# A change to a kernel

A Trainium2 kernel in raw Bass. Each change is traced through the code before it is run; then its result is given, and at the end why.

## The inputs

From the reference program:

~~~python
D_MODEL = 1024
BATCH = 1
SEQ = 256
DEPTH = 1
NSA_WIDTH = D_MODEL // 2
POOL_WIDTH = D_MODEL // 4
SGU_WIDTH = D_MODEL // 4
MIX_WIDTH = NSA_WIDTH + POOL_WIDTH + SGU_WIDTH
NSA_HEADS = 8
NSA_KV_GROUPS = 2
HEADS_PER_GROUP = NSA_HEADS // NSA_KV_GROUPS
HEAD_DIM = NSA_WIDTH // NSA_HEADS
KV_WIDTH = NSA_KV_GROUPS * HEAD_DIM
GATE_WIDTH = NSA_HEADS * 3
CMP_STRIDE = 16
CMP_LEN = 2 * CMP_STRIDE
CMP_HIDDEN = 2 * HEAD_DIM
SEL_BLOCK = 64
SEL_TOPK = 16
N_LOCAL_SEL = 2
SEL_RATIO = SEL_BLOCK // CMP_STRIDE
SEL_AGG = (1.0, 2.0, 2.0, 2.0, 1.0)
FORCE_SCORE = 1e9
WINDOW = 512
Q_BLOCK = 128
REL_BUCKETS = 32
REL_MAX_DIST = 1024
POOL_WINDOWS = (2, 4, 8, 16)
POOL_GROUPS = len(POOL_WINDOWS)
POOL_CH = POOL_WIDTH // POOL_GROUPS
SGU_GROUPS = 4
SGU_CH = SGU_WIDTH // SGU_GROUPS
SGU_CHUNK = 128
IN_WIDTHS = (NSA_WIDTH, KV_WIDTH, KV_WIDTH, KV_WIDTH, KV_WIDTH, KV_WIDTH, KV_WIDTH,
             GATE_WIDTH, POOL_WIDTH, SGU_WIDTH, SGU_WIDTH)
MEM_LEN = 256
def setup_inputs(seed=0):
    out = dict(first_inputs(seed))
    for name, value in second_inputs(seed + 1).items():
        if name != "x":
            out[name + "_2"] = value
    return out
def setup_inputs(seed=0):
    import zlib
    import numpy as np
    out = dict(_drawn_inputs(seed))
    spreads = {}
    factors = {'cmp_b1': 8.0,
     'cmp_b2': 8.0,
     'sgu_norm_b': 8.0,
     'conv_b': 6.794,
     'norm_mix_2': 5.807,
     'gdn_norm_2': 8.0,
     'dsa_q_norm_2': 8.0,
     'dsa_k_norm_2': 8.0,
     'conv_dw_b_2': 8.0,
     'conv_ln_g_2': 64.0,
     'conv_ln_b_2': 43.938,
     'norm_mem_2': 8.0,
     'norm_cross_2': 8.0,
     'xa_q_norm_2': 8.0,
     'xa_k_norm_2': 8.0,
     'norm_mlp_2': 15.185}
    for name, (base, spread) in spreads.items():
        noise = np.random.default_rng([zlib.crc32(name.encode()), seed]).standard_normal(out[name].shape)
        drawn = base * np.exp(spread * noise) if base else spread * noise
        out[name] = __import__('jax').numpy.asarray(drawn.astype(out[name].dtype))
    for name, factor in factors.items():
        out[name] = (out[name] * factor).astype(out[name].dtype)
    return out
~~~

## The kernel

This version passes the check below. Parts that the changes do not touch are left out, as marked.

~~~python
from contextlib import ExitStack
import numpy as np
import concourse.bass as bass
from concourse import mybir
F32 = mybir.dt.float32
F32R = mybir.dt.float32r
ALU = mybir.AluOpType
ACT = mybir.ActivationFunctionType
AX = mybir.AxisListType.X
P = 128
SEQ = 256
TT = SEQ // P
# ... lines 13 to 38 left out
DSA_TOPK = 64
# ... lines 40 to 65 left out
CON, NCON = columns([
# ... lines 67 to 71 left out
CON_FIRST = CON["root_bias"][1]
# ... lines 73 to 122 left out
SPLIT_PRODUCTS = ("mk", "mv", "out", "mq", "wo", "up", "down", "qkv", "z", "out2", "xq", "xwo", "m1", "m2")
SPLIT_STAGES = ("mix", "memkv", "mem", "ffn", "mix2", "cross", "mlp")
MIX_ORDER = (2, 3, 0, 1)
TOPK_ROUNDS = DSA_TOPK // 8
MLP_LAG = 2
MEM_DIM = D // MEM_HEADS
STATS = [(n, t) for n in ("mix", "memkv", "out_post", "mem", "mem2", "wo_post", "ffn", "down_post", "mix2", "cross", "mlp") for t in range(TT)] + [
    ("sgu", t) for t in range(TT)]
NSTAT = len(STATS)
def plan():
# ... lines 133 to 160 left out
    tiles.extend(("up", j) for j in range(FFN_PAIRS))
# ... lines 162 to 194 left out
    units += [("mk", 0), ("mk", 1)] + [("mv", c) for c in range(4)] + [("out", c) for c in MIX_ORDER]
    units += [("mq", 0), ("mk", 2), ("mk", 3)] + [("mq", c) for c in range(1, 4)] + [("wo", c) for c in range(4)]
    units += [("up", 0), ("xk", 0), ("xk", 1)]
    for j in range(FFN_PAIRS + DOWN_LAG):
        if 0 < j < FFN_PAIRS:
            units.append(("up", j))
# ... lines 201 to 212 left out
    for product in ("mv", "o", "out", "wo", "down", "il", "ga", "row_l", "row_d", "ln_mean", "kA", "dl", "vA", "dpT", "out2",
                    "xq_sums", "xwo", "m2"):
        fills += [(product, i) for i in range(1 if product == "ln_mean" else 2 if product in pairs else 4)]
    return tiles, units, fills
def block_kernel(nc, a, out):
    ctx = ExitStack()
    with ctx:
# ... lines 220 to 231 left out
        con = sb("con", [P, NCON])
# ... lines 233 to 247 left out
        def conc(name):
            return con[:, CON[name][0]:CON[name][1]]
# ... lines 250 to 263 left out
        def eps_col(v):
            k = CON["eps"][0] + EPS_VALUES.index(v)
            return con[:, k:k + 1]
# ... lines 267 to 306 left out
        act_parts += [("mix", "wo", c) for c in range(4)] + [("rows", "ffn", t, half) for t in range(TT) for half in range(2)]
# ... lines 308 to 314 left out
        low_drains.update({("mix", "wo", c): lambda c=c: drained(("mo", c)) for c in range(4)})
# ... lines 316 to 320 left out
        def upto(name):
            return sum(u in SPLIT for u in units[:UNIT[name] + 1]) - 1
# ... lines 323 to 335 left out
        first_consts_in = sem("first_consts_in")
# ... lines 337 to 447 left out
        act_s.update({stage: (at_rest[:, 0], at_rest[:, 1]) for stage in
                      ("out", "mem", "wo", "ffn", "out2", "cross", "xwo", "mlp")})
        tail_s = cut_split(24576, 2, 2, 2, SEQ)
        def mix_part(product, p, c):
            if product in ("out", "out2") and c >= 2:
                return tail_s[:, p, c - 2]
            return act_s[product][p][:, 2 * c:2 * c + 2, :]
        slot_of_unit, held_before, in_slot = {}, {}, {}
        phases = ((SPLIT_INPUTS, (None, 20480, 8704, None, 20480, None, 20480)), (("mk", "mv"), (None, 20480)),
                  (("out", "mq", "wo", "up", "down"), (None, 20480, 12288, 8192)),
                  (SPLIT_INPUTS_2 + ("qkv", "z"), (20480, None)),
                  (("out2", "xq", "xwo", "m1", "m2"), (None, 12352, 8192, 20480)))
        for kinds, slots in phases:
            phase_units = [u for u in split_units if (u if isinstance(u, str) else u[0]) in kinds]
            for i, u in enumerate(phase_units):
                at = slots[i % len(slots)]
                slot_of_unit[u] = extra_slot.rearrange("p (s n) -> p s n", s=2) if at is None else cut_split(at, 2, 2048)
# ... lines 465 to 532 left out
        hT_free = {"mix": None, "memkv": full(("gates_parts",)), "mem": acc_filled(("mv", 3)), "mem2": acc_filled(("out", 3)), "ffn": full(("mk", 3)),
# ... lines 534 to 547 left out
        for u in units:
            if u in LAST_OF_UNIT:
                continue
            product = u[0]
            if last_unit[product] == u:
                LAST_OF_UNIT[u] = acc_filled((product, 3))
# ... lines 554 to 565 left out
        def source(u):
# ... lines 567 to 579 left out
            tall = {"mv": "w_mv", "out": "w_out", "wo": "w_mo", "down": "w_down"}
# ... lines 581 to 584 left out
            if kind == "up":
                return (KD, 256), cols(w_up, 256 * i, 256)
            if kind == "qkv":
                return (KD, 256), cols(w_in2, 256 * i, 256)
            if kind == "z":
                return (KD, 256), cols(w_in2, 1536 + 256 * i, 256)
            if kind == "xk":
                return (KD, 256), cols(xa_wkv, 256 * i, 256)
            if kind == "xv":
                return (4, 512), xa_wkv[:, 4 * i:4 * i + 4, 512:1024]
            if kind == "xq":
                return (KD, 256), cols(a["xa_wq"].rearrange("(k p) c -> p k c", p=P), 256 * i, 256)
            if kind == "m1":
                return (KD, 256), cols(a["mlp_w1"].rearrange("(k p) c -> p k c", p=P), 256 * i, 256)
            return (2, D), rows(a[{"out2": "w_out2", "xwo": "xa_wo", "m2": "mlp_w2"}[kind]], i)
        block = ctx.enter_context(nc.Block())
        @block.sync
        def _(sp):
            def load(u):
                i = UNIT[u]
                if i >= RING:
                    held = units[i - RING]
                    sp.wait_ge(*((low_ready, SPLIT[held] + 1) if held in SPLIT else LAST_OF_UNIT[held]))
                shape, src = source(u)
# ... lines 609 to 615 stand in the diff
            sp.dma_start(hots[0:REL_BUCKETS + 1, :], a["hots"]).then_inc(hots_in, 16)
            sp.dma_start(par[:, PAR_FIRST:], a["params"][:, PAR_FIRST:]).then_inc(params_in, 16)
            for u in units[2:4]:
                load(u)
            sp.dma_start(con[:, CON_FIRST:], a["consts"][:, CON_FIRST:]).then_inc(consts_in, 16)
            for u in units[4:]:
                load(u)
            for t in range(TT):
                for half in range(2):
                    sp.wait_ge(*acc_drained(("m2", 2 * t + half)))
                    sp.dma_start(out[P * t:P * t + P, 512 * half:512 * half + 512], x[:, t, 512 * half:512 * half + 512]
                                 ).then_inc(out_done, 16)
            sp.wait_ge(out_done, 16 * 2 * TT)
        @block.gpsimd
        def _(pool):
            chain = [0]
            def link(ins):
                chain[0] += 1
                ins.then_inc(pool_chain, 1)
                pool.wait_ge(pool_chain, chain[0])
            def rstd(name, halves, n=D):
                pool.wait_ge(squares, STATI[name] + 1)
# ... lines 638 to 646 left out
            pool.wait_ge(first_consts_in, 16)
# ... lines 648 to 696 left out
            def conv_taps(first, end):
                for w in range(first, end):
                    term = conv_term[w % 2]
                    link(pool.tensor_scalar(term, y_pad[:, 1, w:w + SEQ], dw[:, 1, w:w + 1], None, ALU.mult))
                    ins = pool.tensor_tensor(conv_y[:, 1, :], conv_y[:, 1, :], term, ALU.add)
                    if w == CONV_TAPS - 1:
                        ins.then_inc(conv_out, 1)
                    else:
                        link(ins)
# ... lines 706 to 709 left out
            conv_taps(1, 18)
            causal_index(0)
            conv_taps(18, 21)
            causal_index(1)
            conv_taps(21, CONV_TAPS)
# ... lines 715 to 748 left out
        def _(act):
# ... lines 750 to 762 left out
                for j, v in enumerate(views):
                    ins = act.activation(spare[:, 0:v.shape[-1]], v, ACT.Square, accum_out=stat(name, j))
                    if j < len(views) - 1:
                        link(ins)
                ins.then_inc(squares, 1)
            def drain(name, dst, src, func=ACT.Copy, **kw):
                act.wait_ge(*full(name))
                return act.activation(dst, src, func, **kw)
            split_done = [0]
            def high_parts(last):
                while split_done[0] < min(last + 1, len(split_units)):
                    i = split_done[0]
                    u = split_units[i]
                    act.wait_ge(*loaded(u))
                    if held_before[u] is not None:
                        act.wait_ge(*LAST_OF_UNIT[held_before[u]])
                    act.activation(slot_of(u)[:, 0, :], weights(u, 2048), ACT.Copy).then_inc(high_ready, 1)
                    split_done[0] += 1
            def high_rows(stage):
                for t in range(TT):
                    for half in range(2):
                        act.wait_ge(*drained(("normT", stage, t, half)))
# ... lines 785 to 790 stand in the diff
            high_parts(upto("q0"))
            high_rows("mix")
            high_parts(upto("kcvc"))
            def halves(name):
                return bank(name)[:, :].rearrange("p (c t) -> p c t", c=2)
            for i in range(2):
                name = (f"q{i}",)
                drain(name, qT[:, 2 * i:2 * i + 2, :], halves(name), scale=DK ** -0.5).then_inc(reader(name), 1)
                high_parts(upto("kskw") + i)
            drain(("kcvc",), kcvcT, halves(("kcvc",))).then_inc(reader(("kcvc",)), 1)
            act.wait_ge(*full(("normT", "mix", 1, 1)))
            act.dma_start(xn[:, :, :], a["mem"].rearrange("(t p) d -> p t d", p=P)).then_inc(mem_in, 16)
            act.wait_ge(*drained(("kcvc",)))
            for g in range(GROUPS):
                src = kcvcT[DK * g:DK * g + DK]
                act.dma_start(pairs[0:DK, :, g, :], src).then_inc(shifted_in, 16)
                act.dma_start(pairs[DK:P, :, g, 0:SEQ - 1], src[:, :, 1:SEQ]).then_inc(shifted_in, 16)
            high_parts(upto("pool"))
            drain(("kskw",), keysT, halves(("kskw",))).then_inc(reader(("kskw",)), 1)
            high_parts(upto("u"))
            drain(("vsvw",), values.rearrange("p j t d -> p t j d"),
                  bank(("vsvw",))[:, :].rearrange("p (t j d) -> p t j d", t=TT, j=2)).then_inc(reader(("vsvw",)), 1)
            drain(("gates_parts",), gate_parts, bank(("gates_parts",))[:, 0:SEQ]).then_inc(reader(("gates_parts",)), 1)
            high_parts(upto("v"))
# ... lines 815 to 821 left out
            high_parts(upto(("mk", 0)))
# ... lines 823 to 832 left out
            high_parts(upto(("mk", 1)))
# ... lines 834 to 844 left out
            for t in range(TT):
# ... lines 846 to 849 left out
                high_parts(upto(("mv", 0)) + t)
                if t == 0:
                    drain_keys(t)
                head_exps(t, HEADS // 2, HEADS)
                act.wait_ge(neg_max, t + 1)
                act.activation(cmp_p[:, t, :, 0:NCMP], cmp_p[:, t, :, 0:NCMP], ACT.Exp).then_inc(exped, 1)
            high_parts(upto(("mv", 3)))
            for t in range(TT):
                for half in range(2):
                    f = ("mv", 2 * t + half)
                    act.wait_ge(*acc_filled(f))
                    act.activation(vm[:, t, 512 * half:512 * half + 512], acc(f)[:, :], ACT.Copy).then_inc(acc_read, 1)
            def high_mix(product, c, src, ready=None):
                if ready is not None:
                    act.wait_ge(*ready)
                act.activation(mix_part(product, 0, c), src, ACT.Copy).then_inc(acts_high, 1)
            high_parts(upto(("out", MIX_ORDER[1])))
            act.wait_ge(mix_tail, 1)
            act.wait_ge(*drained(("pool_out",)))
            for c in MIX_ORDER[:2]:
                high_mix("out", c, mixT[:, 2 * c:2 * c + 2, :])
            for c in MIX_ORDER[2:]:
# ... lines 872 to 881 stand in the diff
                    square((stage, t), [x[:, t, :]])
            post_squares("out", "out_post")
            next_squares("mem", 0)
            drain_keys(2)
            high_rows("mem")
            act.wait_ge(*full(("normT", "mem", 1, 1)))
            act.dma_start(xn[:, :, :], a["mem2"].rearrange("(t p) d -> p t d", p=P)).then_inc(mem2_in, 16)
            drain_keys(3)
            high_parts(upto(("mq", 2)))
            def drain_queries(c):
                drain(("mq", c), qmT[:, 2 * c:2 * c + 2, :], halves(("mq", c)), scale=MEM_DIM ** -0.5).then_inc(reader(("mq", c)), 1)
            for c in range(3):
                if c == 2:
                    high_parts(upto(("wo", 1)))
                drain_queries(c)
                if c == 0:
                    high_parts(upto(("mq", 3)))
                    act.wait_ge(mem2_in, 16)
                    for t in range(TT):
                        square(("mem2", t), [xn[:, t, :]])
                elif c == 1:
                    high_parts(upto(("wo", 0)))
                    for t in range(TT):
                        act.wait_ge(rstd_ready, STATI[("mem2", t)] + 1)
                        act.activation(xn[:, t, :], xn[:, t, :], ACT.Copy, scale=stat(("mem2", t))).then_inc(normed, 1)
            for hp in range(2):
                if hp:
                    high_parts(upto(("wo", 2)))
                    drain_queries(3)
                for t in range(TT):
                    act.wait_ge(neg_max, TT + 2 * hp + t + 1)
                    for j in range(2):
                        h = 2 * hp + j
                        ins = act.activation(mprobs[t][:, h, :], bank(("ms", t, hp))[:, SEQ * j:SEQ * j + SEQ], ACT.Exp,
                                             bias=msoft[:, t, 0, h:h + 1], accum_out=msoft[:, t, 1, h:h + 1])
# ... lines 917 to 924 stand in the diff
            drain_cross_keys(0)
            high_rows("ffn")
            drain_cross_keys(1)
            cw = parc("conv_w").rearrange("p (j g w) -> p j g w", g=2, w=3)
            cb = parc("conv_b").rearrange("p (j g) -> p j g", g=2)
            def last_tap(j):
                name = ("up", j)
                act.wait_ge(*full(name))
                if j >= 3:
                    act.wait_ge(gated, j - 2)
                for g in range(2):
                    ins = act.activation(conv[j % 3][:, g, :], bank(name)[:, SEQ * g:SEQ * g + SEQ], ACT.Identity,
                                         scale=cw[:, j, g, 2:3], bias=cb[:, j, g:g + 1])
                ins.then_inc(tap2, 1)
            def gate_gelu(j):
                act.wait_ge(*drained(("up", j)))
                if j >= 2:
                    act.wait_ge(gated, j - 1)
                act.activation(act_g[j % 2], conv[j % 3][:, 0, :], ACT.Gelu_apprx_tanh).then_inc(gate_act, 1)
            for j in range(FFN_PAIRS + 1):
                if j < FFN_PAIRS:
                    high_parts(min(upto(("up", j)) + ffn_ahead(j), last_down))
                    last_tap(j)
                    high_parts(min(before(("up", j + 1)) + ffn_ahead(j + 1), last_down))
                if j >= 1:
                    gate_gelu(j - 1)
            high_parts(upto("ug0"))
            post_squares("down", "down_post")
# ... lines 953 to 958 left out
            high_parts(upto("ug1"))
            high_parts(upto("cq"))
            drain(("ug1",), gate_s, halves(("ug1",)), ACT.Sigmoid).then_inc(reader(("ug1",)), 1)
            high_parts(upto("ck"))
            drain(("cq",), cqT, halves(("cq",))).then_inc(reader(("cq",)), 1)
            high_parts(upto(("qkv", 0)))
            drain(("ck",), ckvT, bank(("ck",))[:, 0:SEQ])
            act.activation(kidxT, bank(("ck",))[:, SEQ:512], ACT.Copy).then_inc(reader(("ck",)), 1)
            high_parts(upto(("qkv", 1)))
# ... lines 968 to 1002 left out
            high_parts(upto(("qkv", 2)))
# ... lines 1004 to 1017 left out
            for i in range(1, 6):
                if i == 1:
                    gdn_last_tap(1)
                high_parts(upto(("qkv", i)) + 2)
# ... lines 1022 to 1043 left out
            high_parts(upto(("out2", MIX_ORDER[0])))
# ... lines 1045 to 1094 left out
            for n in range(NCHUNK):
# ... lines 1096 to 1098 left out
                if n == 0:
# ... lines 1100 to 1104 left out
                    high_parts(upto(("out2", MIX_ORDER[1])))
                elif n == 2:
                    act.wait_ge(*drained(("ws", NCHUNK - 1)))
                    high_parts(upto(("out2", MIX_ORDER[2])))
# ... lines 1109 to 1113 left out
            high_parts(upto(("out2", MIX_ORDER[3])))
            for c in MIX_ORDER[2:]:
                high_mix("out2", c, mixT[:, 2 * c:2 * c + 2, :], drained(("row_all", "o", c)))
            high_parts(upto(("xq", 1)))
            def squares_of_sum(product, stage):
                for t in range(TT):
                    act.wait_ge(*acc_drained((product, 2 * t + 1)))
# ... lines 1121 to 1124 left out
            high_parts(upto(("xwo", 0)))
# ... lines 1126 to 1145 left out
            high_parts(upto(("m1", 1)))
# ... lines 1147 to 1149 left out
            high_parts(upto(("m1", 2)))
            for j in range(MLP_UNITS):
                high_parts(upto(("m1", j)) + 3)
# ... lines 1153 to 1159 left out
                high_parts(before(("m1", j + 1)) + 3)
            high_parts(len(split_units) - 1)
        @block.vector
        def _(dve):
# ... lines 1164 to 1178 left out
            def norm_by_token_tile(stage):
                to = norm_target.get(stage, hT)
                if hT_free[stage] is not None:
# ... lines 1182 to 1195 left out
            def drain_norm(stage):
                free, to = hT_free[stage], norm_target.get(stage, hT)
                if free is not None:
# ... lines 1199 to 1211 left out
            def low_parts(last):
                while split_done[0] < min(last + 1, len(split_units)):
                    i = split_done[0]
                    dve.wait_ge(high_ready, i + 1)
                    slot = slot_of(split_units[i])
                    dve.tensor_tensor(slot[:, 1, :], weights(split_units[i], 2048), slot[:, 0, :], ALU.subtract
                                      ).then_inc(low_ready, 1)
                    split_done[0] += 1
# ... lines 1220 to 1300 left out
            low_parts(upto(("mv", 0)))
# ... lines 1302 to 1306 left out
            low_parts(upto(("mv", 1)))
            name = ("sgu_out",)
            dve.wait_ge(*full(name))
            for c in range(2):
                ins = dve.tensor_tensor(mixT[:, 6 + c, :].rearrange("p (t i) -> p t i", t=TT),
                                        bank(name)[:, SEQ * c:SEQ * c + SEQ].rearrange("p (t i) -> p t i", t=TT),
                                        parc("sgu_bias")[:, P * c:P * c + P].unsqueeze(1).broadcast_to([P, TT, P]), ALU.add)
            ins.then_inc(reader(name), 1)
            dve.wait_ge(*drained(name))
            dve.wait_ge(*drained(("u",)))
            dve.tensor_tensor(mixT[:, 6:8, :], mixT[:, 6:8, :], uT, ALU.mult).then_inc(mix_tail, 1)
            for t in range(TT):
                dve.wait_ge(exped, (HEADS + 1) * (t + 1))
                den = soft[:, t, 1, :, 0:3]
                link(dve.tensor_reduce(soft[:, t, 1, :, 0], cmp_p[:, t, :, 0:NCMP], AX, ALU.add))
                link(dve.tensor_scalar(den, den, 1.0, None, ALU.max))
                link(dve.reciprocal(den, den))
                link(dve.tensor_tensor(den, den, gates[:, t, :, :], ALU.mult))
                dve.tensor_tensor(cmp_p[:, t, :, 0:NCMP], cmp_p[:, t, :, 0:NCMP],
                                  den[:, :, 0:1].broadcast_to([P, HEADS, NCMP]), ALU.mult).then_inc(weighed, 1)
                for h in range(HEADS):
                    dve.tensor_tensor(probs[t][h], probs[t][h],
# ... lines 1329 to 1335 stand in the diff
                dve.wait_ge(*full(name))
                dve.tensor_copy(cmp_pT[:, :, P * t:P * t + P], bank(name)[:, 0:SEQ].rearrange("p (g t) -> p g t", g=GROUPS)
                                ).then_inc(reader(name), 1)
            def low_mix(product, c, src):
                dve.wait_ge(*high_there(("mix", product, c)))
                return dve.tensor_tensor(mix_part(product, 1, c), src, mix_part(product, 0, c), ALU.subtract)
            for h in range(HEADS):
                if h in (2, 5):
                    low_parts(upto(("out", MIX_ORDER[int(h == 5)])))
                if h in (5, 7):
                    c = MIX_ORDER[int(h == 7)]
                    low_mix("out", c, mixT[:, 2 * c:2 * c + 2, :]).then_inc(acts_low, 1)
                if h == 4:
                    dve.wait_ge(heads_done, 1)
                elif h == 6:
                    dve.wait_ge(*acc_filled(("o", 0)))
                for t in range(TT):
                    name = ("pT", t, h)
                    n = t + 1
                    dve.wait_ge(*full(name))
# ... lines 1356 to 1364 stand in the diff
                        dve.scalar_tensor_tensor(out=xn[:, t, c], in0=acc((product, 2 * t + half))[:, :],
                                                 scalar=stat((stage, t)), in1=post_gain[:, c], op0=ALU.mult,
                                                 op1=ALU.mult).then_inc(acc_read, 1)
                    dve.wait_ge(*acc_drained((product, 2 * t + 1)))
                    dve.tensor_tensor(x[:, t, :], x[:, t, :], xn[:, t, :], ALU.add).then_inc(x_done, 1)
                    dve.wait_ge(x_done, 2 * (n_gain - 1) + t + 1)
            for c in MIX_ORDER[2:]:
                low_mix("out", c, acc(("o", c))[:, :].rearrange("p (c t) -> p c t", c=2)).then_inc(acc_read, 1)
            low_parts(upto(("mq", 1)))
            post_norm("out", "out_post", 1)
            norm_by_token_tile("mem")
            low_parts(upto(("mq", 3)))
            drain_norm("mem2")
            low_parts(upto(("wo", 0)))
            def memory_maxima(hp):
                for t in range(TT):
                    dve.wait_ge(*full(("ms", t, hp)))
                    dve.tensor_reduce(msoft[:, t, 0, 2 * hp:2 * hp + 2],
                                      bank(("ms", t, hp))[:, :].rearrange("p (h s) -> p h s", h=2), AX, ALU.max,
                                      negate=True).then_inc(neg_max, 1)
            def memory_weights(hp):
                for t in range(TT):
                    dve.wait_ge(*drained(("ms", t, hp)))
                    den = msoft[:, t, 1, 2 * hp:2 * hp + 2]
                    link(dve.reciprocal(den, den))
                    dve.tensor_tensor(mprobs[t][:, 2 * hp:2 * hp + 2, :], mprobs[t][:, 2 * hp:2 * hp + 2, :],
                                      den.unsqueeze(2).broadcast_to([P, 2, SEQ]), ALU.mult).then_inc(weighed, 1)
            def memory_turned(t, hp):
                name = ("mpT", t, hp)
                dve.wait_ge(*full(name))
                dve.tensor_copy(mprobsT[:, 2 * hp:2 * hp + 2, :, P * t:P * t + P],
                                bank(name)[:, :].rearrange("p (h s t) -> p h s t", h=2, s=TT)
                                ).then_inc(reader(name), 1)
            def memory_lows(c):
                low_mix("wo", c, bank(("mo", c))[:, :].rearrange("p (c t) -> p c t", c=2)).then_inc(reader(("mo", c)), 1)
            memory_maxima(0)
            memory_weights(0)
            low_parts(upto(("wo", 1)))
            for t in range(TT):
                memory_turned(t, 0)
            memory_maxima(1)
            memory_weights(1)
            memory_lows(0)
            memory_turned(0, 1)
            memory_lows(1)
            memory_turned(1, 1)
# ... lines 1411 to 1418 stand in the diff
                name = ("up", j)
                dve.wait_ge(tap2, j + 1)
                for s in (1, 2):
                    for g in range(2):
                        c = conv[j % 3][:, g, s:SEQ]
                        ins = dve.scalar_tensor_tensor(out=c, in0=bank(name)[:, SEQ * g:SEQ * g + SEQ - s],
                                                       scalar=cw[:, j, g, 2 - s:3 - s], in1=c, op0=ALU.mult, op1=ALU.add)
                    if s == 1:
                        link(ins)
                ins.then_inc(reader(name), 1)
            def gate_times_value(j):
                dve.wait_ge(gate_act, j + 1)
                if j >= 4:
                    dve.wait_ge(unit_spent, SPENT[("down", (j - 4) // 2)])
                dve.tensor_tensor(prod_s[j % 4][:, 0, :], act_g[j % 2], conv[j % 3][:, 1, :], ALU.mult)
                link(dve.tensor_tensor(prod[j % 2], act_g[j % 2], conv[j % 3][:, 1, :], ALU.mult))
                dve.tensor_tensor(prod_s[j % 4][:, 1, :], prod[j % 2], prod_s[j % 4][:, 0, :], ALU.subtract
                                  ).then_inc(gated, 1)
            for j in range(FFN_PAIRS + 1):
                if j < FFN_PAIRS:
                    low_parts(min(upto(("up", j)) + ffn_ahead(j), last_down))
                    taps(j)
                    low_parts(min(before(("up", j + 1)) + ffn_ahead(j + 1), last_down))
# ... lines 1442 to 1444 left out
            post_norm("down", "down_post", 3)
            norm_by_token_tile("mix2")
            low_parts(upto("ug1"))
            link(dve.memset(y_pad[:, :, 0:CONV_TAPS - 1], 0.0))
            low_parts(upto("cq"))
            name = ("ug0",)
            dve.wait_ge(*full(name))
            dve.wait_ge(*drained(("ug1",)))
            dve.tensor_tensor(y_pad[:, :, CONV_TAPS - 1:CONV_TAPS - 1 + SEQ], bank(name)[:, :].rearrange("p (c t) -> p c t", c=2),
                              gate_s, ALU.mult).then_inc(reader(name), 1)
            dw = parc("conv_dw").rearrange("p (c w) -> p c w", c=2)
            dve.wait_ge(*drained(("ug0",)))
            def conv_taps(first, end):
                y = conv_y[:, 0, :]
                for w in range(first, min(end, CONV_TAPS)):
                    src = y_pad[:, 0, w:w + SEQ]
                    if w == 0:
                        ins = dve.tensor_scalar(y, src, dw[:, 0, 0:1], parc("dw_b")[:, 0:1], ALU.mult, ALU.add)
                    else:
                        ins = dve.scalar_tensor_tensor(out=y, in0=src, scalar=dw[:, 0, w:w + 1], in1=y, op0=ALU.mult,
                                                       op1=ALU.add)
                    if w == CONV_TAPS - 1:
# ... lines 1467 to 1475 stand in the diff
            conv_taps(18, 27)
            gconv = parc("gdn_conv").rearrange("p (c w) -> p c w", w=4)
            def gdn_taps(i):
                name = ("qkv", i)
                dve.wait_ge(tap3, i + 1)
                for s in (1, 2, 3):
                    for c in range(2):
                        o = qkv[:, 2 * i + c, s:SEQ]
                        ins = dve.scalar_tensor_tensor(out=o, in0=bank(name)[:, SEQ * c:SEQ * c + SEQ - s],
                                                       scalar=gconv[:, 2 * i + c, 3 - s:4 - s], in1=o, op0=ALU.mult,
                                                       op1=ALU.add)
                    if s < 3:
                        link(ins)
                ins.then_inc(reader(name), 1)
            u_row, ln_row = row_tmp[0:4, 0, :], row_tmp[0:4, 1, :]
            dec, last_less = gate_rows[0:4, 3, :], gate_rows[0:4, 2, :]
            dve.wait_ge(softplus_ln, 1)
            link(dve.scalar_tensor_tensor(out=ln_row, in0=u_row, scalar=0.0, in1=ln_row, op0=ALU.max, op1=ALU.add))
            link(dve.tensor_scalar(ln_row, ln_row, a_rate[0:4, :], -1.0, ALU.mult, ALU.mult))
            link(dve.tensor_tensor_scan(dec, conc("chunk_keep")[0:4, :], ln_row, 0.0, ALU.mult, ALU.add))
            def by_chunk(v):
                return v.rearrange("p (n i) -> p n i", n=NCHUNK)
# ... lines 1498 to 1504 left out
            conv_taps(27, CONV_TAPS)
# ... lines 1506 to 1522 left out
            def topk_rounds(t, n):
                if rounds_done[t] == 0:
                    dve.wait_ge(idx_causal, t + 1)
                for _ in range(n):
                    rounds_done[t] += 1
                    link(dve.max(top8[:, t, :], idx_score[t]))
                    ins = dve.match_replace(out=idx_score[t], in_to_replace=top8[:, t, :], in_values=idx_score[t],
                                            imm_value=PICKED)
                    if rounds_done[t] == TOPK_ROUNDS:
                        ins.then_inc(picked, 1)
                    else:
                        link(ins)
# ... lines 1535 to 1538 left out
            topk_rounds(0, 1)
            low_parts(upto(("qkv", 4)))
            gdn_taps(2)
            topk_rounds(0, 1)
            low_parts(upto(("qkv", 5)))
            gdn_taps(3)
            topk_rounds(0, 1)
            low_parts(upto(("z", 0)))
            gdn_taps(4)
            topk_rounds(0, 4)
            row_inverse("all")
            gdn_taps(5)
            low_parts(upto(("z", 1)))
            qT2, kT2, vT2 = qkv[:, 0:4, :], qkv[:, 4:8, :], qkv[:, 8:12, :]
            for i in range(4):
                f = ("row_l", i)
                dve.wait_ge(*acc_filled(f))
                dve.tensor_tensor(qkv[:, 2 * i:2 * i + 2, :], qkv[:, 2 * i:2 * i + 2, :],
                                  acc(f)[:, :].rearrange("p (c t) -> p c t", c=2), ALU.mult).then_inc(acc_read, 1)
            for i, (raw, n, gain) in enumerate(((dqT, 2, "dq_norm"), (dkT, 1, "dk_norm"))):
                f = ("row_d", i)
                dve.wait_ge(*acc_filled(f))
                out = raw.rearrange("p c t -> p (c t)") if n == 2 else raw
                dve.scalar_tensor_tensor(out=out, in0=out, scalar=parc(gain), in1=acc(f)[:, 0:SEQ * n], op0=ALU.mult,
                                         op1=ALU.mult).then_inc(acc_read, 1)
            dve.wait_ge(*acc_drained(("row_l", 3)))
            for i in range(2):
                name = ("br", i)
                dve.wait_ge(*full(name))
# ... lines 1568 to 1574 stand in the diff
                ins = dve.scalar_tensor_tensor(out=conv_y[:, c, :], in0=acc(f)[:, 0:SEQ], scalar=-1.0 / SEQ, in1=conv_y[:, c, :],
                                               op0=ALU.mult, op1=ALU.add)
            ins.then_inc(acc_read, 1)
            def heads(name):
                return bank(name)[:, :].rearrange("p (h d) -> p h d", h=GDN_HEADS)
            def acc_heads(f):
                return acc(f)[:, :].rearrange("p (h d) -> p h d", h=GDN_HEADS)
            def col(t, kind):
                return gate_cols[:, t, kind, :].unsqueeze(2).broadcast_to([P, GDN_HEADS, P])
            def blocks_of(name):
                return bank(name)[:, 0:SEQ].rearrange("p (h i) -> p h i", h=GDN_HEADS)
            for kind in ("kk", "qk"):
                for t in range(TT):
                    name = (kind, t)
                    dve.wait_ge(*full(name))
# ... lines 1590 to 1596 stand in the diff
                dve.wait_ge(*acc_filled(f))
                dve.tensor_tensor(bke[t], acc_heads(f), col(t, 1), ALU.mult)
                dve.tensor_tensor(kdec[t], acc_heads(f), col(t, 2), ALU.mult).then_inc(acc_read, 1)
            def values_by_token(t):
                f = ("vA", t)
                dve.wait_ge(*acc_filled(f))
                dve.tensor_tensor(bv[t], acc_heads(f), col(t, 0), ALU.mult).then_inc(acc_read, 1)
            def conv_scaled():
                dve.wait_ge(*drained(("ln_var",)))
                link(dve.reciprocal(conv_sq[:, 0, :], conv_sq[:, 0, :]))
                dve.tensor_tensor(conv_y, conv_y, conv_sq[:, 0:1, :].broadcast_to([P, 2, SEQ]), ALU.mult).then_inc(conv_norm, 1)
            def sparse_maxima(t):
                dve.wait_ge(dmask_ready, t + 1)
                for par in range(2):
                    f = ("dl", 2 * t + par)
                    n = P * (t + 1)
                    dve.wait_ge(*acc_filled(f))
                    for j in range(2):
                        h = 2 * j + par
                        ins = dve.tensor_tensor_reduce(dprobs[t][:, h, :], acc(f)[:, n * j:n * j + n], dmask[t], -1.0,
                                                       LARGEST, ALU.add, ALU.min, dsoft[:, t, 0, h:h + 1])
                        if j == 0:
# ... lines 1619 to 1624 left out
                dve.tensor_tensor(dprobs[t], dprobs[t], den.unsqueeze(2).broadcast_to([P, DSA_HEADS, P * (t + 1)]),
                                  ALU.mult).then_inc(d_weighed, 1)
            def sparse_turned(t):
                for par in range(2):
                    f = ("dpT", 2 * t + par)
                    n = t + 1
                    dve.wait_ge(*acc_filled(f))
                    dve.tensor_copy(dprobsT[par][:, :, 0:n, P * t:P * t + P],
                                    acc(f)[:, 0:SEQ * n].rearrange("p (j s t) -> p j s t", j=2, s=n)
                                    ).then_inc(acc_read, 1)
            def cross_keys_scaled(i):
                name = ("row_all", "xk", i)
                dve.wait_ge(*full(name))
                dve.scalar_tensor_tensor(out=xkT[:, 2 * i:2 * i + 2, :], in0=xkT[:, 2 * i:2 * i + 2, :],
                                         scalar=parc("xk_norm"), in1=bank(name)[:, :].rearrange("p (c t) -> p c t", c=2),
                                         op0=ALU.mult, op1=ALU.mult).then_inc(reader(name), 1)
            signs = conc("signs").rearrange("p (l i) -> p l i", l=LEVELS)
            def signed(level):
                for t in range(TT):
                    name = ("y", level, t)
                    dve.wait_ge(*full(name))
                    dve.tensor_tensor(step_s[level % 2][t], blocks_of(name),
# ... lines 1647 to 1652 stand in the diff
            conv_scaled()
            sparse_maxima(0)
            signed(2)
            sparse_maxima(1)
            signed(3)
            for t in range(TT):
                values_by_token(t)
            signed(4)
            low_parts(upto(("out2", MIX_ORDER[0])))
            signed(5)
            sparse_weights(0)
            name = ("w", LEVELS - 1, 0)
            dve.wait_ge(last_cleared, TT)
            dve.wait_ge(*full(name))
            for half in range(2):
                rows_h = slice(CHUNK * half, CHUNK * half + CHUNK)
                ins = dve.tensor_copy(invT[0][rows_h, :, CHUNK * half:CHUNK * half + CHUNK], blocks_of(name)[rows_h])
            ins.then_inc(reader(name), 1)
            sparse_weights(1)
            sparse_turned(0)
            dve.wait_ge(*drained(("dr", 1)))
            dve.wait_ge(*drained(("dr", 0)))
# ... lines 1675 to 1722 left out
            def add_product(product):
                for t in range(TT):
                    for half in range(2):
                        f = (product, 2 * t + half)
# ... lines 1727 to 1787 left out
        def _(pe):
# ... lines 1789 to 1793 left out
            def keep_clock_up(ps, steps):
                for _ in range(steps):
                    pe.matmul(ps[:, :], ident, con[:, 0:512], start=True, stop=True)
# ... lines 1797 to 1880 left out
            def split_pair(name, stage, unit=None, between=None):
                ps = open_tile(name)
                unit = name if unit is None else unit
                pe.wait_ge(low_ready, SPLIT[unit] + 1)
                w = split_weights(unit, KD, 256)
                for c in range(2):
                    for k in range(KD):
                        if between is not None:
                            between(KD * c + k)
# ... lines 1890 to 1907 left out
            def split_tall(name, unit, stage, between=None):
# ... lines 1909 to 1911 left out
                for t in range(TT):
                    for k in range(KD):
                        if between is not None:
                            between(KD * t + k)
# ... lines 1916 to 1931 left out
            def split_last_units(unit_names, first, lhs, ready=None):
                for t in range(TT):
                    for n, unit in enumerate(unit_names):
                        if t == 0:
                            if ready is not None:
# ... lines 1937 to 1961 left out
            def open_product(product):
                if FILL[(product, 0)]:
                    pe.wait_ge(acc_read, FILL[(product, 0)])
            pe.wait_ge(first_consts_in, 16)
# ... lines 1966 to 2055 left out
            split_pair(("mk", 0), "memkv", between=within_key)
# ... lines 2057 to 2077 left out
            open_product("mv")
            for i in range(4):
                split_product_unit(("mv", i), i == 0, i == 3,
# ... lines 2081 to 2178 left out
            def wo_rows(c):
                return lambda p, kk, t: act_s["wo"][p][:, 2 * c + kk, P * t:P * t + P]
# ... lines 2181 to 2190 left out
            pe.wait_ge(*acc_drained(("mv", 3)))
# ... lines 2192 to 2196 left out
            open_product("wo")
            pe.wait_ge(*low_there(("mix", "wo", 0)))
            split_product_unit(("wo", 0), True, False, wo_rows(0))
# ... lines 2200 to 2203 left out
            pe.wait_ge(*low_there(("mix", "wo", 1)))
            split_product_unit(("wo", 1), False, False, wo_rows(1))
            split_last_units([("wo", c) for c in (2, 3)], False,
                             lambda n, p, kk, t: act_s["wo"][p][:, 2 * (2 + n) + kk, P * t:P * t + P],
                             lambda n: low_there(("mix", "wo", 2 + n)))
# ... lines 2209 to 2212 left out
            for j in range(FFN_PAIRS + DOWN_LAG):
                if j == 0:
                    rows_split("ffn")
                if j < FFN_PAIRS:
                    split_pair(("up", j), "ffn")
# ... lines 2218 to 2667 left out
def kernel(**inputs):
# ... lines 2669 to 2677 left out
    arrays = {
        "x": i["x"][0], "mem": i["mem"][0], "params": small_parameters(i), "consts": shape_constants(),
# ... lines 2680 to 2696 left out
~~~

## The check

Each version is built for the chip and then run in the instruction-level simulator with its race detector on. The run must end, and the outputs must be finite and agree with the reference within bounds. A version can fail by a data race, a semaphore race, a deadlock, NaN or inf, wrong values, a read of memory that it has not written, or a refusal by the build. The simulator fills memory that was never written with NaN and refuses most reads of bytes that still belong to an earlier tile. The race detector takes semaphore waits and drains, with what follows from them, as order. Queue order serves between TensorE's matmuls and transposes, except in the row-tile case below; on another engine it does not order a compute instruction's write after an earlier compute instruction's read, whatever the distance. It also counts as data races, when nothing orders them, two engines on one PSUM bank and 32-partition quadrant, reads included; two matmuls from different row tiles of one tiling mode into one bank and quadrant; and two Pool instructions in which different Q7 cores both read or both write the same 16 partitions, the cores being counted from each operand's start partition. A wait on an engine's compute instruction covers its earlier compute instructions. Most reads of SBUF or PSUM bytes last written under another tensor's name are refused, padding included.

## Change 1, to the kernel above

~~~diff
--- before.py
+++ after.py
@@ -609,7 +609,6 @@
                 sp.dma_start(weights(u, *shape), src).then_inc(unit_loaded[i % RING], 16)
             sp.dma_start(x[:, 0, :], a["x"][0:P, :]).then_inc(x_in[0], 16)
             sp.dma_start(x[:, 1, :], a["x"][P:2 * P, :]).then_inc(x_in[1], 16)
-            sp.dma_start(con[:, 0:CON_FIRST], a["consts"][:, 0:CON_FIRST]).then_inc(first_consts_in, 16)
             sp.dma_start(par[:, 0:PAR_FIRST], a["params"][:, 0:PAR_FIRST]).then_inc(first_params_in, 16)
             for u in units[:2]:
                 load(u)
@@ -785,6 +784,7 @@
                         act.activation(act_s[stage][0][:, 4 * half:4 * half + 4, P * t:P * t + P],
                                        norm_target.get(stage, hT)[:, 4 * half:4 * half + 4, P * t:P * t + P], ACT.Copy
                                        ).then_inc(acts_high, 1)
+            act.dma_start(con[:, 0:CON_FIRST], a["consts"][:, 0:CON_FIRST]).then_inc(first_consts_in, 16)
             for t in range(TT):
                 act.wait_ge(x_in[t], 16)
                 square(("mix", t), [x[:, t, :]])
@@ -872,10 +872,12 @@
                 act.wait_ge(*acc_filled(("o", 1)))
                 high_mix("out", c, acc(("o", c))[:, :].rearrange("p (c t) -> p c t", c=2))
             high_parts(upto(("mq", 1)))
-            def post_squares(product, stage):
+            def post_squares(product, stage, between=None):
                 for t in range(TT):
                     act.wait_ge(*acc_filled((product, 2 * t + 1)))
                     square((stage, t), [acc((product, 2 * t + half))[:, :] for half in range(2)])
+                    if t == 0 and between is not None:
+                        between()
             def next_squares(stage, n_updates):
                 for t in range(TT):
                     act.wait_ge(x_done, n_updates + t + 1)
@@ -917,8 +919,8 @@
                     ins.then_inc(reader(("ms", t, hp)), 1)
             for c in range(4):
                 high_mix("wo", c, halves(("mo", c)), full(("mo", c)))
-            high_parts(upto(("up", 1)))
-            post_squares("wo", "wo_post")
+            high_parts(upto(("up", 0)))
+            post_squares("wo", "wo_post", lambda: high_parts(upto(("up", 1))))
             next_squares("ffn", 2)
             def drain_cross_keys(c):
                 drain(("xk", c), xkT[:, 2 * c:2 * c + 2, :], halves(("xk", c))).then_inc(reader(("xk", c)), 1)
@@ -1329,7 +1331,7 @@
                                       den[:, h, 1:3].unsqueeze(2).broadcast_to([P, 2, P * (t + 1)]), ALU.mult
                                       ).then_inc(weighed, 1)
                     if h % 4 == 3:
-                        low_parts(upto(("mv", 0)) + 2 * t + h // 4)
+                        low_parts(min(upto(("mv", 1)) + 2 * t + h // 4, upto(("mv", 3))))
             low_parts(upto(("mv", 3)))
             for t in range(TT):
                 name = ("cmp_pT", t)
@@ -1356,9 +1358,11 @@
                     dve.tensor_copy(probsT[h % 4][:, :, 0:n, P * t:P * t + P],
                                     bank(name)[:, 0:SEQ * n].rearrange("p (j s t) -> p j s t", j=2, s=n)
                                     ).then_inc(reader(name), 1)
-            def post_norm(product, stage, n_gain):
+            def post_norm(product, stage, n_gain, between=None):
                 dve.wait_ge(gain_in, 16 * n_gain)
                 for t in range(TT):
+                    if t and between is not None:
+                        between()
                     dve.wait_ge(rstd_ready, STATI[(stage, t)] + 1)
                     for half in range(2):
                         c = slice(512 * half, 512 * half + 512)
@@ -1411,8 +1415,8 @@
             low_parts(upto(("wo", 2)))
             for c in range(2, 4):
                 memory_lows(c)
-            low_parts(upto(("up", 1)))
-            post_norm("wo", "wo_post", 2)
+            low_parts(upto(("up", 0)))
+            post_norm("wo", "wo_post", 2, lambda: low_parts(upto(("up", 1))))
             norm_by_token_tile("ffn")
             cw = parc("conv_w").rearrange("p (j g w) -> p j g w", g=2, w=3)
             def taps(j):
@@ -1467,9 +1471,9 @@
                         ins.then_inc(conv_out_low, 1)
                     else:
                         link(ins)
-            conv_taps(0, 5)
+            conv_taps(0, 2)
             low_parts(upto("ck"))
-            conv_taps(5, 11)
+            conv_taps(2, 11)
             low_parts(upto(("qkv", 0)))
             conv_taps(11, 18)
             low_parts(upto(("qkv", 1)))
@@ -1568,7 +1572,7 @@
                 dve.tensor_tensor(kbT[:, 2 * i:2 * i + 2, :], bank(name)[:, :].rearrange("p (c t) -> p c t", c=2),
                                   kT2[:, 2 * i:2 * i + 2, :], ALU.mult).then_inc(reader(name), 1)
             topk_rounds(0, TOPK_ROUNDS - 7)
-            topk_rounds(1, 3)
+            topk_rounds(1, 5)
             f = ("ln_mean", 0)
             dve.wait_ge(*acc_filled(f))
             for c in range(2):
@@ -1590,7 +1594,7 @@
                     dve.wait_ge(*acc_drained(("ga", t)))
                     dve.tensor_tensor(pair_of[t][:, :, 0, :] if kind == "kk" else qkT[t], blocks_of(name), gamma[t], ALU.mult
                                       ).then_inc(reader(name), 1)
-            topk_rounds(1, TOPK_ROUNDS - 3)
+            topk_rounds(1, 2)
             def keys_by_token(t):
                 f = ("kA", t)
                 dve.wait_ge(*drained(("cols",)))
@@ -1647,6 +1651,7 @@
                                       signs[:, level, :].unsqueeze(1).broadcast_to([P, GDN_HEADS, CHUNK]), ALU.mult
                                       ).then_inc(reader(name), 1)
             signed(0)
+            topk_rounds(1, TOPK_ROUNDS - 7)
             for t in range(TT):
                 keys_by_token(t)
             signed(1)
~~~

### Trace

Step 1. The diff, hunk by hunk.
- SP: the DMA of `con[:, 0:CON_FIRST]` with `first_consts_in` +16 is removed.
- Act: the same DMA and increment are added before the "mix" squares.
- Act `post_squares`: a callback `between` after t == 0. For "wo" it is `high_parts(upto(("up", 1)))`, and the call before stops at ("up", 0). Touches `high_ready`, `squares` and the split slots.
- DVE `low_parts` in the weighing loop: bound raised by one unit, capped at ("mv", 3). Touches `low_ready`.
- DVE `post_norm`: a callback before t == 1. For "wo" it lowers ("up", 1).
- DVE `conv_taps`: split 0..5, 5..11 becomes 0..2, 2..11 around `low_parts(upto("ck"))`.
- DVE `topk_rounds(1, .)`: 3 and 5 become 5, 2 and 1, the last one after `signed(0)`. Touches `top8`, `idx_score[1]`, `picked`.

Step 2. The moved constants DMA. Exactly one DMA still increments `first_consts_in`, by 16. The printed waits are Pool's and PE's `wait_ge(first_consts_in, 16)`. The Act queue already issues DMAs (`act.dma_start(xn...)`), and the Trainium skill's DMA page puts ACT among the HWDGE issuers, so the operand is legal. The destination columns are disjoint from `con[:, CON_FIRST:]`, whose own DMA keeps `consts_in`.
Could a reader that waits only for `consts_in` have leaned on SP's order? That page says completion is not FIFO per issuing engine. The printed Act lines ahead of the DMA define functions; the instruction itself has no wait. Act lines 750 to 762 are left out, so an Act wait on this semaphore above it cannot be excluded on paper. The next Act work is `wait_ge(x_in[t], 16)` and Square, which read `x`, not `con`. No cycle appears.

Step 3. ("up", 1) on Act. Phase slots are (None, 20480, 12288, 8192) over out 0..3, mq 0..3, wo 0..3, up 0, up 1. So up 0 takes index 12, slot None, and up 1 takes index 13, slot 20480, after ("wo", 1). The new Act order is: high up 0, square wo_post t=0 after `acc_filled(("wo", 1))`, high up 1, square t=1. High up 1 waits for `loaded(("up", 1))` and the end of ("wo", 1). PE runs `split_product_unit(("wo", 1), ...)` before `split_last_units` for wo 2 and 3, so ("wo", 1) is spent before any wo output is filled.
Can the load wait for something now postponed? `load` waits for the low part, or the last use, of `units[i - RING]`, an earlier unit. The split units before up 1 end with up 0, and DVE lowers up 0 before `post_norm`. The order of `high_ready` increments is unchanged.

Step 4. The matching DVE side. Order: low up 0, `post_norm` t=0, low up 1, `post_norm` t=1. At t=0 DVE waits `rstd_ready` for wo_post 0, which Pool makes from `squares`; Act raises `squares` for t=0 before high up 1. Then low up 1 waits `high_ready` for up 1, given by Act between its two squares, with nothing from DVE's t=1. Then DVE t=1 waits for wo_post 1, whose squares follow. No ring is formed: of the other engines' work, Act at t=1 waits only for `acc_filled(("wo", 3))`. The remaining `post_squares` and `post_norm` calls default to `between=None`. `if t and between is not None` is false at t=0 and fires once at t=1.
PSUM: DVE reading wo outputs of t=0 while Act squares t=1 was already possible, because `rstd_ready` for t=0 never waited for t=1; the added instructions between them work on weights in SBUF. The slot keeps its read guard `low_ready`, and writing it later only moves it further from ("wo", 1).

Step 5. The weighing loop. HEADS is 8. With mv0..mv3 consecutive split units, the new bounds are: t=0 h=3, mv1 (already done by `low_parts(upto(("mv", 1)))` above); t=0 h=7, mv2; t=1 h=3, min(mv3, mv3); t=1 h=7, min(mv4, mv3) = mv3. Before, mv2 came at t=1 h=3 and mv3 at t=1 h=7.
So DVE now waits for high mv2 before any t=1 weighing. Act issues high mv2 in `high_parts(upto(("mv", 3)))`, after its t=1 exps. Does Act's t=1 need DVE's t=1? Its printed waits are `neg_max` >= 2 and the exps. DVE's printed loop raises only `weighed`, never `neg_max`, so those maxima do not come from inside it. DVE also drains no bank in the loop; `cmp_pT` is drained after it. Further, DVE's earlier low mv1 already needed Act's t=1 `high_parts(upto(("mv", 0)) + 1)`, so Act was by then past t=0.

Step 6. The slot side of the same question. Phase slots (None, 20480) run mk0, mk1, mv0, mv1, mv2, mv3, so high mv2 waits for PE to finish mv0, and high mv3 for mv1. Would PE need a `weighed` count from t=1 before finishing mv0? At t=0 h=7 all nine t=0 counts (one compressed, eight heads) are out, since the h=7 multiply precedes `low_parts`. A PE wait for a count of 10 or more placed before mv0 would hang. PE prints `open_product("mv")`, then the four mv units; mv is the first product in the loop that adds to `fills`, so `open_product` waits only for the reads of the score fills ahead of it, which DVE makes before the weighing loop. PE lines 2057 to 2077, and those from 2081, which hold the rest of the call, are left out. The printed consumers of weighed probabilities (`cmp_pT`, then `pT`) are drained by DVE only after low mv3, which fits transposes after mv but does not prove it. At t=1 h=3, mv3 needs mv1, with 14 counts out. This stays the open risk.

Step 7. `conv_taps(0, 2)` then (2, 11), (11, 18), (18, 27), (27, CONV_TAPS): contiguous, with no tap lost or repeated. Taps 0 and 1 are each linked, so tap 2 reads a completed `y`. `low_parts(upto("ck"))` waits for Act's high ck, which follows the `ug1` drain; DVE had already waited `drained(("ug1",))` before the taps. Act's path to it reads no tap result.

Step 8. Top-k. TOPK_ROUNDS = 64 // 8 = 8. Tile 0 gets 1+1+1+4 = 7, then 1. Tile 1 gets 5+2+1 = 8, so the eighth round increments `picked` once, after tile 0's. Each earlier round ends with `link`, so the split leaves `max` ordered after `match_replace`.
Between rounds 7 and 8 `signed(0)` writes `step_s[0]`. Could that overlay `idx_score[1]`? Formerly the final scores had to survive for whoever consumes `picked` while `signed(0)` ran, with no printed wait in `signed` for that consumer; an overlay would have raced then.
Does `signed(0)` need the second `picked`? It waits `full(("y", 0, t))` from PE. The masks enter on DVE in `sparse_maxima(1)`, after `signed(2)` and after the eighth round, behind `dmask_ready` >= 2. A hang would need left-out Pool work for y0 queued behind the second mask; no printed line shows it.

Step 9. Weighing. No certain fault was found. The riskiest new dependence is DVE's wait for high mv2 at t=0 h=7; it closes with `open_product("mv")`, which waits only for score reads that DVE makes before the weighing loop, and with nine `weighed` counts already given. The next is the postponed eighth round, closed by the placing of `sparse_maxima(1)`. If a fault exists it would most likely be a deadlock through left-out PE or Pool waits. The forecast is a pass.

Verdict before the run: it passes the check (chance of passing: 75 in 100).

### Result

The version passed the check. It also gave the right result on a Trainium2 chip.

## Why change 1 passed

A near version deadlocked:

~~~text
DeadlockException: Deadlock detected!
simulate(): machine quiescent with 52 timeline(s) still parked — deadlock:
  core 0 I-122: parked on SemWait { wait: SyncWait { sync_type: semaphore, id: 112, ant_name: Some("weights_low_ready"), wait_mode: sem_ge_imm, wait_value: Some(25), wait_reg: None }, receive_overhead_ns: 0 }
  core 0 I-2077: parked on SemWait { wait: SyncWait { sync_type: semaphore, id: 111, ant_name: Some("weights_high_ready"), wait_mode: sem_ge_imm, wait_value: Some(25), wait_reg: None }, receive_overhead_ns: 7 }
[cut]
~~~

From that version to this one:

~~~diff
--- before.py
+++ after.py
@@ -920,4 +920,5 @@
             for c in range(4):
                 high_mix("wo", c, halves(("mo", c)), full(("mo", c)))
+            high_parts(upto(("up", 0)))
             post_squares("wo", "wo_post", lambda: high_parts(upto(("up", 1))))
             next_squares("ffn", 2)
~~~

The place that could most easily break is the split in front of `post_squares("wo", ...)`. Its first wait, `acc_filled(("wo", 1))`, is the t = 0, half = 1 output, not weight unit 1. PE fills it through `split_last_units` over units ("wo", 2) and ("wo", 3), so ("wo", 3) must be split first. The last printed Act call before this is `high_parts(upto(("wo", 2)))`. Only `high_parts(upto(("up", 0)))` then raises ("wo", 3), together with ("up", 0).

The near version lacks that line. Its callback raises ("up", 1) and everything before it, but only after the t = 0 square, which waits for that output. PE waits for `low_ready`, DVE for `high_ready`, Act for PE: a ring. The message fits: waits for 25 on both semaphores. Seven split inputs, two mk, four mv, four out, four mq and four wo units make 25, so the missing unit is likely ("wo", 3). The split list is not printed; the count takes seven split inputs, as the seven slots of their phase suggest, and mk 2 and 3 as unsplit.

In this version ("up", 1) alone is postponed. It takes the slot of ("wo", 1), which PE has spent before those outputs fill. DVE mirrors the order, lowering ("up", 0) before `post_norm` and ("up", 1) between its two tiles. The rule comes from the code: a wait on a product must follow the high parts of every unit that product reads.

The trace in hindsight. The forecast was right. Steps 3 and 4 decided it: they show that ("up", 1) can go between the two squares without a ring. No step's final conclusion is false. Step 5 says that the weighing loop raises only `weighed`; its `low_parts` call also raises `low_ready`, but the point that `neg_max` is not raised there stands.

Step 3 is incomplete: its order "high up 0, square wo_post t=0" leaves out ("wo", 3), which the same call raises and without which the square never starts. Step 9 ranks the mv2 wait as riskiest; the near run shows a sharper edge.

Steps 2, 6 and 8 rested partly on left-out lines (Act before the constants DMA, PE around mv, Pool work), and step 6 also on the fills ahead of mv, which are not printed. The pass settles their deadlock doubts for the simulator; the chip run gave the right result as well.

To carry over. When a callback postpones weight splits past a wait on a product, list every unit that the call before the wait still raises, and check that it covers all units that product reads, not only the unit it names.
